# A change to a kernel

A Trainium2 kernel in raw Bass. Each change is traced through the code before it is run; then its result is given, and at the end why.

## The inputs

From the reference program:

~~~python
D_MODEL = 1024
BATCH = 1
SEQ = 256
DEPTH = 1
D_MIX = 2 * D_MODEL
EPS = 1e-6
NEG_INF = -1e30
ATT_WIDTH = D_MIX // 4
ATT_HEAD_DIM = 64
ATT_HEADS = ATT_WIDTH // ATT_HEAD_DIM
MOBA_BLOCK = 256
MOBA_TOPK = 3
MOBA_Q_CHUNK = 32
SSM_WIDTH = D_MIX // 2
SSM_HEAD_DIM = 64
SSM_HEADS = SSM_WIDTH // SSM_HEAD_DIM
SSM_GROUPS = 2
SSM_STATE = 128
SSM_CONV = 4
SSM_CHUNK = 128
SSM_CONV_DIM = SSM_WIDTH + 2 * SSM_GROUPS * SSM_STATE
MLSTM_WIDTH = D_MIX // 4
MLSTM_HEAD_DIM = 128
MLSTM_HEADS = MLSTM_WIDTH // MLSTM_HEAD_DIM
MLSTM_CONV = 4
MLSTM_CHUNK = 128
FFN_HIDDEN = 11 * D_MODEL // 4
FFN_CONV = 3
PROJ_SIZES = (ATT_WIDTH, ATT_WIDTH, ATT_WIDTH,
              SSM_WIDTH, SSM_CONV_DIM, SSM_HEADS,
              2 * MLSTM_WIDTH, MLSTM_WIDTH, MLSTM_WIDTH,
              MLSTM_HEADS, MLSTM_HEADS)
P_IN = sum(PROJ_SIZES)
kernel_name = "hybrid_moba_ssd_mlstm_convglu"
~~~

The reference program's inputs, by name, type and shape:

~~~text
x: float32 [1, 256, 1024]
norm1_w: float32 [1, 1024]
w_in: float32 [1, 1024, 6168]
q_norm_w: float32 [1, 64]
k_norm_w: float32 [1, 64]
ssm_conv_w: float32 [1, 4, 1536]
ssm_conv_b: float32 [1, 1536]
ssm_dt_bias: float32 [1, 16]
ssm_a_log: float32 [1, 16]
ssm_d: float32 [1, 16]
ssm_norm_w: float32 [1, 1024]
mlstm_conv_w: float32 [1, 4, 1024]
mlstm_conv_b: float32 [1, 1024]
mlstm_i_bias: float32 [1, 4]
mlstm_f_bias: float32 [1, 4]
mlstm_norm_w: float32 [1, 512]
w_out: float32 [1, 2048, 1024]
norm2_w: float32 [1, 1024]
ffn_w_up: float32 [1, 1024, 5632]
ffn_conv_w: float32 [1, 3, 2816]
ffn_conv_b: float32 [1, 2816]
ffn_w_down: float32 [1, 2816, 1024]
~~~

## The kernel

This version passes the check below. Parts that the changes do not touch are left out, as marked.

~~~python
from contextlib import ExitStack
import concourse.bass as bass
from concourse import mybir
F32 = mybir.dt.float32
F32R = mybir.dt.float32r
ACT = mybir.ActivationFunctionType
ALU = mybir.AluOpType
AX = mybir.AxisListType
P = 128
EPS = 1e-6
NEG = -1e30
def columns(D, SH):
    AW, SW = D // 2, D
    MW = D // 2
# ... lines 15 to 21 left out
    GC = 512
# ... lines 23 to 25 left out
def build(nc, A, out):
    _, T, D = A["x"].shape
    NT = T // P
    KD = D // P
    AW, DH = D // 2, 64
    AH = AW // DH
    SW = D
    SH, NG = SW // 64, 2
    MW = D // 2
    MH = MW // P
    FH = A["w_down"].shape[0] * 2
    FC = FH // P
    FJ = FC // 2
    GC = 512
# ... lines 40 to 42 left out
    assert (T, D, SH, AH, MH) == (256, 1024, 16, 8, 4) and FC % 2 == 0 and FJ % 2 == 1
    GROUPS, _, _ = columns(D, SH)
# ... lines 45 to 50 left out
    with ExitStack() as ctx:
        def sb(name, shape, dt=F32):
            return ctx.enter_context(nc.sbuf_tensor(name, shape, dt))
        def sem(name):
            return ctx.enter_context(nc.semaphore(name))
        x_pad = sb("x_pad", [P, NT, D + 1])
        x_sb = x_pad[:, :, 0:D]
        w_b = sb("w_b", [P, KD + NR * 2048])
        wraw = w_b[:, KD:].rearrange("p (r n) -> p r n", r=NR)
        n1 = w_b[:, 0:KD]
        whi = sb("whi", [P, NR, 2048], F32R)
        wlo = sb("wlo", [P, NR, 2048], F32R)
        hT = sb("hT", [P, KD, 2, T], F32R)
# ... lines 64 to 66 left out
        xn = sb("xn", [P, NT, D])
        yT = xn[:, :, :].rearrange("p a n -> p (a n)").rearrange("p (c t) -> p c t", c=KD)
        stat = sb("stat", [P, 40])
        par = sb("par", [P, P + 4 * FC + 2 + 4 + KD])
        ident = sb("ident", [P, P])
# ... lines 72 to 75 left out
        rdiag = sb("rdiag", [P, NT, P])
# ... lines 77 to 94 left out
        w24 = seg_b[:, 2 * P:2 * P + KD * 68].rearrange("p (k n) -> p k n", k=KD)
# ... lines 96 to 101 left out
        szT = sz_b[:, :].rearrange("p (c t) -> p c t", c=KD)
# ... lines 103 to 108 left out
        Cst = xw_b[:, 512:512 + MH * VA].rearrange("p (h e) -> p h e", h=MH)
        EL = xw_b[:, 0:1024].rearrange("p (c l) -> p c l", c=KD)
        Wm_b = sb("Wm_b", [P, NT * MH * VA])
        Wm = Wm_b[:, 0:1024].rearrange("p (h c t) -> p h c t", h=MH, c=NT)
        w24hi, w24lo = (m[:, :, :].rearrange("p c t -> p (c t)")[:, 0:KD * 68].rearrange("p (k n) -> p k n", k=KD)
                        for m in (mixT_hi, mixT_lo))
        nu = Wm_b[:, :].rearrange("p (c h e) -> p c h e", c=NT, h=MH)
        st_b = sb("st_b", [P, 1024])
        Sst = st_b[:, :].rearrange("p (g n) -> p g n", g=NG)
        sw = st_b[:, :].rearrange("p (c h t) -> p c h t", c=NT, h=MH)
        low = st_b[:, :].rearrange("p (h j t) -> p h j t", h=2, j=2)
        gv = mqkT[:, 0:4, :].rearrange("p (h j) t -> p h j t", h=2)
        cb_b = sb("cb_b", [P, 512])
        cbT = cb_b[:, :].rearrange("p (g c l) -> p g c l", g=NG, c=NT)
        glu = cb_b[:, :].rearrange("p (i t) -> p i t", i=2)
        btok = sb("btok", [P, NG, P])
        gT_hi = mixT_hi[:, 0:4, :].rearrange("p (a i) t -> p a i t", a=2)
        gT_lo = mixT_lo[:, 0:4, :].rearrange("p (a i) t -> p a i t", a=2)
        pj = [ctx.enter_context(nc.psum_tensor(f"pj{i}", [P, 1024], F32)) for i in range(2)]
# ... lines 128 to 134 stand in the diff
            return ap.rearrange("p (b h) e -> p b h e", b=2)[:, :, :, 0:P + 1]
        C_DT, C_LD, C_DTE = (0, 16), (32, 48), 80
        C_G, C_ENM, C_WI = (96, 100), (104, 108), 112
        _, p_n2, p_scw, p_scb, p_mcw, p_mcb, p_mn, p_sn = 0, 8, 16, 64, 76, 108, 116, 120
        p_fcw, p_fcb, p_qn = P, P + 3 * FC, P + 4 * FC
        p_b3 = p_qn + 2
# ... lines 141 to 147 stand in the diff
            seg_exp seg_masked mt_ready y_ps y_added
            kt_ps ktok_ready sc_ps sw_ready cst_ps cst_copied num0_ps nu_part int1_ps int1_done num1_ps
            h_ready mnorm_sq mnorm_ssq mnorm_rt ml_rows mlT_ps mlT_hi mlT_lo
            qk_sq qk_ms qk_rt qk_rows qkT_ps qk_normed s_ps p_masked p_exp p_scaled pT_ps pT_copied o_ps att_hi att_lo
            yg_ready yg_sq yg_sum yg_ssq yg_ms yg_rt yg_r ssmT_hi ssmT_lo x2_att x2_g0
            x2_ps x2_ready ssq2 ms2 rt2 r2_ready rdiag_ready rbc_ps rbc_ready h2_ps h2_hi h2_lo gscaled
            low_copied summed gbase gtap gconv gact gprod ghi glo tail_added last_ps res_ready out_done""".split()
        s = type("Signals", (), {name: sem(name) for name in names})
        wdma = [s.wdma0, s.wdma1, s.wdma2]
        w0_in = [s.w0_in0, s.w0_in1, s.w0_in2, s.w0_in2]
        ld_rows = nc.dram_tensor("ld_rows", [1, SH * T], F32)
        m_rows_d = nc.dram_tensor("m_rows_d", [1, MH * T], F32)
        block = ctx.enter_context(nc.Block())
        def in_unit(u):
            return A["w_in"][(u - 1) * P:u * P, :]
        def out_unit(i):
            return A["w_out"][i * P:(i + 1) * P, :]
        def up_unit(j, half):
# ... lines 166 to 178 left out
        def high(h, part):
            return pj[h][:, :].rearrange("p (j x) -> p j x", j=2)[:, :, part * T:(part + 1) * T]
        TAIL = [(0, 0, 512), (0, 512, 512), (1, 0, 512), (1, 512, 256), (1, 768, 256)]
        def tail_home(k):
            t, at, n = TAIL[k]
            return mx[t][:, at:at + n] if k < 3 else pj[k - 3][:, 0:n]
# ... lines 185 to 190 left out
        def lo_ready(eng, u):
            if isinstance(u, int) and u == 0:
                eng.wait_ge(s.w0_lo, 4)
            elif isinstance(u, int) and u == 1:
                eng.wait_ge(s.w1_lo, 4)
# ... lines 196 to 203 left out
        @block.sync
        def _(sp):
# ... lines 206 to 220 left out
            def spread_el():
                sp.wait_ge(s.st_ps, 1)
                for a in range(2):
                    rows = ld_rows.ap().rearrange("o (c a t) -> o c a t", a=2, t=T)[:, :, a, P:T]
                    sp.dma_start(EL[64 * a:64 * a + 64, :, :], rows.to_broadcast([64, KD, P])).then_inc(s.el_spread, 16)
            rows_jobs = {8: [(keep_rows, ())], 9: [(spread_m, ())], 10: [(spread_ld, (0,)), (spread_ld, (1,))],
                         15: [(spread_el, ())], 18: [(spread_ld, (2,))], 20: [(spread_ld, (3,))]}
            sp.dma_start(x_sb[:, 0, :], A["x"][0, 0:P, :]).then_inc(s.x_in0, 16)
            sp.dma_start(x_sb[:, 1, :], A["x"][0, P:T, :]).then_inc(s.x_in1, 16)
            sp.dma_start(w_b[:, 0:KD + 512], A["w0a"][:, :]).then_inc(s.w0_in0, 16)
            sp.dma_start(w_b[:, KD + 512:KD + 1024], A["w0b"][:, :]).then_inc(s.w0_in1, 16)
            sp.dma_start(w_b[:, KD + 1024:KD + 2048], A["w0c"][:, :]).then_inc(s.w0_in2, 16)
            sp.dma_start(w24, A["w24"].rearrange("p (k n) -> p k n", k=KD)).then_inc(s.w24_in, 16)
# ... lines 234 to 257 left out
            sp.dma_start(out[0, 0:P, :], x_sb[:, 0, :]).then_inc(s.out_done, 16)
            for k in (2, 3, 4):
                t, at, n = TAIL[k]
                sp.wait_ge(s.res_ready, k + 1)
                sp.dma_start(out[0, P:T, at:at + n], x_sb[:, t, at:at + n]).then_inc(s.out_done, 16)
            sp.wait_ge(s.out_done, 16 * 4)
        NCONST = 9
        @block.gpsimd
        def _(pool):
            n = [0]
            def const(ins):
                n[0] += 1
                ins.then_inc(s.consts, 1)
                pool.wait_ge(s.consts, n[0])
            const(pool.memset(ones[:, :], 1.0))
            const(pool.memset(x_pad[:, :, D:D + 1], (EPS * D) ** 0.5))
            const(pool.memset(ident[:, :], 0.0))
            const(pool.affine_select(out=ident[:, :], in_=ident[:, :], compare_op=ALU.not_equal, fill=1.0, base=0,
                                     pattern=[[-1, P]], channel_multiplier=1))
            const(pool.memset(vaug[:, :, :, P:VA], 1.0))
            const(pool.memset(cmask[:, :], 0.0))
            const(pool.affine_select(out=cmask[:, 0:P], in_=cmask[:, 0:P], compare_op=ALU.is_ge, fill=NEG, base=0,
                                     pattern=[[-1, P]], channel_multiplier=1))
            const(pool.affine_select(out=cmask[:, P:384], in_=cmask[:, P:384], compare_op=ALU.is_ge, fill=NEG, base=P,
# ... lines 282 to 287 stand in the diff
            pool.wait_ge(s.w0_lo, 4)
            nc.gpsimd.tensor_tensor(w24lo, w24, w24hi.bitcast(F32), ALU.subtract).then_inc(s.w24_lo, 1)
            def split(u):
                pool.wait_ge(s.hi_done, hi_count(u))
                nc.gpsimd.tensor_tensor(wlo[:, u % NR, :], wraw[:, u % NR, :], whi[:, u % NR, :].bitcast(F32),
                                        ALU.subtract).then_inc(s.lo_pool, 1)
            for u in POOL_UNITS:
                if u < 10:
                    split(u)
            pool.wait_ge(s.w_exp, MH * NT)
            wv = Wm_b[:, 0:1024].rearrange("p (a t) -> p a t", t=P)
            pool.affine_select(out=wv, in_=wv, compare_op=ALU.is_ge, fill=0.0, base=0,
                               pattern=[[0, MH * NT], [1, P]], channel_multiplier=-1).then_inc(s.w_sel, 1)
            for u in POOL_UNITS:
                if 10 <= u < 13:
                    split(u)
            for j in range(4):
                pool.wait_ge(s.seg_exp, 4 * NT * (j + 1))
# ... lines 306 to 311 left out
        @block.scalar
        def _(act):
# ... lines 314 to 320 left out
            def row_norm(ready, ssq, ms, rt, col, between=None):
                for t in range(NT):
# ... lines 323 to 325 left out
                    nc.scalar.activation(junk, x_sb[:, t, :], ACT.Square,
                                         accum_out=stat[:, col + t:col + t + 1]).then_inc(ssq, 1)
                    act.wait_ge(ms, t + 1)
                    r = stat[:, col + 2 + t:col + 3 + t]
                    nc.scalar.activation(r, r, ACT.Sqrt).then_inc(rt, 1)
            def transposed_hi(ps_sem, hi_sem, dst, pcol, banks, only=None):
                for b in range(banks) if only is None else [only]:
                    act.wait_ge(ps_sem, b + 1)
                    for i in range(2):
                        c = 2 * b + i
                        nc.scalar.activation(dst[:, c, :], bank[b][:, i * T:(i + 1) * T], ACT.Copy,
                                             scale=par[:, pcol + c:pcol + c + 1]).then_inc(hi_sem, 1)
# ... lines 338 to 342 left out
            def conv_base(g, b):
# ... lines 344 to 346 left out
                for i in range(2):
                    w, bias = conv_params(g, b, i, 3)
                    k = 2 * b + i
                    nc.scalar.activation(acc[:, b, i, :], pj[g % 2][:, k * T:(k + 1) * T], ACT.Identity,
                                         bias=par[:, bias:bias + 1], scale=par[:, w:w + 1]).then_inc(s.conv_base, 1)
# ... lines 352 to 355 left out
            def rows_softplus():
# ... lines 357 to 359 left out
                nc.scalar.activation(r_e, r_e, ACT.Exp, scale=-1.0).then_inc(s.rows_e, 1)
# ... lines 361 to 363 left out
            def rows_exps():
                act.wait_ge(s.rows_mx, 1)
                nc.scalar.activation(r_dec[:, 0:P], ld[:, 0:P], ACT.Exp, bias=ld[:, P - 1:P], scale=-1.0).then_inc(s.rows_ex, 1)
                nc.scalar.activation(r_enm, r_enm, ACT.Exp, scale=-1.0).then_inc(s.rows_ex, 1)
                nc.scalar.activation(r_wi[:, P:T], mrow[:, P:T], ACT.Exp, bias=mstart[:, 0:1], scale=-1.0).then_inc(s.rows_ex, 1)
            def w_exp():
                act.wait_ge(s.mb_spread, 16)
                act.wait_ge(s.cols_ready, 3)
                for h in range(MH):
                    for c in range(NT):
                        nc.scalar.activation(Wm[:, h, c, :], Wm[:, h, c, :], ACT.Exp, scale=-1.0,
# ... lines 375 to 391 left out
            def mv_copy():
                group_computed(G_MV)
                nc.scalar.copy(vaug[:, :, :, 0:P],
                               pj[G_MV % 2][:, :].rearrange("p (c h d) -> p c h d", c=NT, h=MH)).then_inc(s.mv_ready, 1)
# ... lines 396 to 401 left out
            def qk_square(g):
                group_computed(g)
                nc.scalar.activation(qk_rows[:, g - G_AQ, :], pj[g % 2][:, :], ACT.Square).then_inc(s.qk_sq, 1)
# ... lines 405 to 408 left out
            def qk_evac(i):
                act.wait_ge(s.qkT_ps, i + 1)
                nc.scalar.activation(qkT[:, 4 * i:4 * i + 4, :], mx[0][:, :].rearrange("p (c t) -> p c t", c=4), ACT.Copy,
                                     scale=par[:, p_qn + i:p_qn + i + 1]).then_inc(s.qk_normed, 1)
            def av_copy():
                group_computed(G_AV)
                nc.scalar.copy(v_att, pj[G_AV % 2][:, :].rearrange("p (c n) -> p c n", c=NT)).then_inc(s.av_ready, 1)
            def mo_evac():
                group_computed(G_MO)
                nc.scalar.activation(so, pj[G_MO % 2][:, :].rearrange("p (c n) -> p c n", c=NT), ACT.Sigmoid).then_inc(s.mo_ready, 1)
# ... lines 419 to 422 left out
            def z_evac(i, rows=(0, 1)):
                group_computed(G_Z + i)
                for c in rows:
                    nc.scalar.activation(szT[:, 4 * i + 2 * c:4 * i + 2 * c + 2, :],
                                         pj[(G_Z + i) % 2][:, c * 512:(c + 1) * 512].rearrange("p (b t) -> p b t", b=2),
                                         ACT.Silu).then_inc(s.z_ready, 1)
            def p_exp(h):
                act.wait_ge(s.p_masked, h + 1)
                for t, (a, b) in enumerate(((0, P), (P, 384))):
                    nc.scalar.activation(pr[:, h % 5, a:b], pr[:, h % 5, a:b], ACT.Exp, scale=SCALE_A,
# ... lines 433 to 441 left out
            def m_norm(c):
# ... lines 443 to 446 left out
                nc.scalar.activation(stat[:, 8 + 4 * c:12 + 4 * c], stat[:, 8 + 4 * c:12 + 4 * c], ACT.Sqrt).then_inc(s.mnorm_rt, 1)
# ... lines 448 to 450 left out
            def y_hi(g):
                for c in range(4 * g, 4 * g + 4):
                    nc.scalar.activation(hT_hi[:, c, :], yT[:, c, :], ACT.Copy, scale=par[:, p_sn + c:p_sn + c + 1]).then_inc(s.ssmT_hi, 1)
            def y_root():
                act.wait_ge(s.yg_ms, 1)
                nc.scalar.activation(stat[:, 20:24], stat[:, 20:24], ACT.Sqrt).then_inc(s.yg_rt, 1)
# ... lines 457 to 503 left out
            at(23, att_hi, 1)
            at(23, pT_copy, 5)
            at(23, exp_table)
            at(23, p_exp, 6)
            at(23, p_exp, 7)
            at(23, transposed_hi, s.mlT_ps, s.mlT_hi, mixT_hi[:, 4:8, :], p_mn, 2)
            first_at(25, att_hi, 2)
            first_at(27, att_hi, 3)
            first_at(24, pT_copy, 6)
            at(24, pT_copy, 7)
            for g in range(NG):
                at(25, y_square, g)
                at(26 + g, y_hi, g)
            at(28, y_root)
            def piece_hi(u, k):
                if u == 0:
                    act.wait_ge(w0_in[k], 16)
                else:
                    act.wait_ge(s.wdma1, 16)
# ... lines 523 to 529 stand in the diff
            def root_of_mean(t, ready, done, other):
                act.wait_ge(ready, 16)
                nc.scalar.activation(junk[:, 0:D // 2 + 1], x_pad[:, t, D // 2:D + 1], ACT.Square,
                                     accum_out=stat[:, 4 + t:5 + t]).then_inc(done, 1)
                act.wait_ge(done, 1)
                act.wait_ge(other, 1)
                nc.scalar.activation(stat[:, 2 + t:3 + t], stat[:, 4 + t:5 + t], ACT.Sqrt, bias=stat[:, t:t + 1],
# ... lines 537 to 560 stand in the diff
                    job(*args)
                split(u + 2)
                for job, args in jobs.get(u, []):
                    job(*args)
            def x2_square(half, t):
                act.wait_ge(s.x2_ready, 2 * half + t + 1)
                cs = slice(half * 512, (half + 1) * 512)
                nc.scalar.activation(xn[:, t, cs], x_sb[:, t, cs], ACT.Square,
                                     accum_out=stat[:, 32 + 2 * half + t:33 + 2 * half + t]).then_inc(s.ssq2, 1)
            def x2_hi(half):
                for b in (2 * half, 2 * half + 1):
                    act.wait_ge(s.h2_ps, b + 1)
                    for i in range(2):
                        c = 2 * b + i
                        nc.scalar.activation(hT_hi[:, c, :], bank[b][:, i * T:(i + 1) * T], ACT.Copy,
                                             scale=par[:, p_n2 + c:p_n2 + c + 1]).then_inc(s.h2_hi, 1)
            split(U_FFN + 1)
            x2_square(0, 0)
            x2_square(0, 1)
# ... lines 580 to 583 left out
            nc.scalar.activation(stat[:, 36:38], stat[:, 36:38], ACT.Sqrt).then_inc(s.rt2, 1)
# ... lines 585 to 588 left out
            def gate_base(i, b):
                act.wait_ge(s.gscaled, i + 1)
                for k in range(2):
                    nc.scalar.activation(acc[:, 0, k, :], gr[:, k, :], ACT.Identity,
                                         bias=par[:, bass.ds(i * 2 + (p_fcb + k), 1)],
                                         scale=par[:, bass.ds(i * 2 + (p_fcw + 2 * FC + k), 1)]).then_inc(s.gbase, 1)
            def last_gate(i, b):
                for k in range(2):
# ... lines 597 to 599 left out
                    nc.scalar.activation(acc[:, 0, k, :], gr[:, k, :], ACT.Identity,
                                         bias=par[:, p_fcb + 2 * i + k:p_fcb + 2 * i + k + 1],
                                         scale=par[:, p_fcw + 2 * FC + 2 * i + k:p_fcw + 2 * FC + 2 * i + k + 1]).then_inc(s.gbase, 1)
# ... lines 603 to 634 left out
        @block.vector
        def _(dve):
# ... lines 637 to 642 left out
            def link(ins):
                mark(ins)
                settled()
# ... lines 646 to 655 left out
            def row_norm(ssq, ms, rt, rows, col, before=None):
                for t in range(NT):
                    if before:
                        before(t)
                    r = stat[:, col + 2 + t:col + 3 + t]
                    dve.wait_ge(ssq, t + 1)
                    nc.vector.tensor_scalar(r, stat[:, col + t:col + t + 1], 1.0 / D, EPS, ALU.mult, ALU.add).then_inc(ms, 1)
                    dve.wait_ge(rt, t + 1)
                    link(nc.vector.reciprocal(r, r))
                    nc.vector.tensor_scalar(xn[:, t, :], x_sb[:, t, :], r, None, ALU.mult).then_inc(rows, 1)
# ... lines 666 to 673 left out
            def rows_softplus():
                dve.wait_ge(s.small_ps, 1)
                mark(nc.vector.tensor_scalar(r_u[:, 0, :], bank[0][0:16, 0:T], bias3[0:16, 0:1], None, ALU.add))
                link(nc.vector.tensor_scalar(r_u[:, 1, :], bank[0][32:48, 0:T], -1.0, None, ALU.mult))
                mark(nc.vector.tensor_scalar(r_u[0:4, 1, :], r_u[0:4, 1, :], bias3[0:4, 1:2], None, ALU.subtract))
                link(nc.vector.tensor_scalar(r_li, bank[0][64:68, 0:T], bias3[64:68, 2:3], None, ALU.add))
# ... lines 680 to 683 left out
                link(nc.vector.scalar_tensor_tensor(out=r_e, in0=r_v, scalar=1.0, in1=r_e, op0=ALU.subtract, op1=ALU.subtract))
                dve.wait_ge(s.rows_l, 1)
                link(nc.vector.tensor_tensor(r_l, r_l, r_e, ALU.subtract))
                link(nc.vector.scalar_tensor_tensor(out=r_u, in0=r_u, scalar=0.0, in1=r_l, op0=ALU.max, op1=ALU.add))
            def rows_scans():
                dve.wait_ge(s.expa_r, 1)
                link(nc.vector.tensor_scalar(r_dta, r_u[:, 0, :], expa[:, 0:1], -1.0, ALU.mult, ALU.mult))
                for c in range(NT):
                    q = slice(c * P, (c + 1) * P)
# ... lines 693 to 695 left out
                link(nc.vector.tensor_tensor(r_g, r_li, r_cumf, ALU.subtract))
                link(nc.vector.tensor_tensor_scan(mrow[:, 0:P], ones[0:4, :], r_g[:, 0:P], 0.0, ALU.mult, ALU.max))
                link(nc.vector.tensor_tensor(mstart[:, :], r_cumf[:, P - 1:P], mrow[:, P - 1:P], ALU.add))
                link(nc.vector.tensor_tensor_scan(mrow[:, P:T], ones[0:4, :], r_g[:, P:T], mstart[:, 0:1], ALU.mult, ALU.max))
# ... lines 700 to 708 left out
            def conv_taps(g, b):
                dve.wait_ge(s.conv_base, 4 * g + 2 * b + 2)
                for back in (1, 2, 3):
                    for i in range(2):
# ... lines 713 to 715 left out
                        ins = nc.vector.scalar_tensor_tensor(out=acc[:, b, i, back:T], in0=pj[g % 2][:, k * T:(k + 1) * T - back],
# ... lines 717 to 724 left out
            def xs_evac(c, half):
                dve.wait_ge(s.xs_ps, 2 * c + half + 1)
                ps = bank[2 * c + half].rearrange("p (h d) -> p h d", h=8)
                cs = slice(half * GC, (half + 1) * GC)
                def of(ap):
                    return ap.rearrange("p (h d) -> p h d", h=8)
                if c == 0:
                    nc.vector.tensor_tensor(of(xw_b[:, cs]), ps, heads(cols[:, C_DTE + 8 * half:C_DTE + 8 * half + 8], 64), ALU.mult)
                d = C_DT[c] + 8 * half
                nc.vector.tensor_tensor(of(xdt[:, c, cs]), ps, heads(cols[:, d:d + 8], 64), ALU.mult).then_inc(s.xs_done, 1)
# ... lines 735 to 779 left out
            def m_rows(c):
                dve.wait_ge(s.nu_part, c + 1)
                den = stat[:, 24 + 4 * c:28 + 4 * c]
                raw = nu[:, c, :, P:P + 1].rearrange("p h o -> p (h o)")
                link(nc.vector.scalar_tensor_tensor(out=den, in0=raw, scalar=-1.0, in1=raw, op0=ALU.mult, op1=ALU.max))
                link(nc.vector.tensor_tensor(den, den, cols[:, C_ENM[c]:C_ENM[c] + 4], ALU.max))
                link(nc.vector.reciprocal(den, den))
                nv = nu[:, c, :, 0:P]
                nc.vector.tensor_tensor(nv, nv, heads(den, P), ALU.mult).then_inc(s.h_ready, 1)
            def m_ssq(c):
                dve.wait_ge(s.mnorm_sq, c + 1)
                st = stat[:, 8 + 4 * c:12 + 4 * c]
                link(nc.vector.tensor_reduce(st, junk[:, c * 512:(c + 1) * 512].rearrange("p (h d) -> p h d", h=MH), AX.X, ALU.add))
                nc.vector.tensor_scalar(st, st, 1.0 / P, EPS, ALU.mult, ALU.add).then_inc(s.mnorm_ssq, 1)
            def m_gate(c):
                dve.wait_ge(s.mnorm_rt, c + 1)
                dve.wait_ge(s.mo_ready, 1)
                st = stat[:, 8 + 4 * c:12 + 4 * c]
                link(nc.vector.reciprocal(st, st))
                nv = nu[:, c, :, 0:P]
                link(nc.vector.tensor_tensor(nv, nv, heads(st, P), ALU.mult))
                nc.vector.tensor_tensor(nv, nv, so[:, c, :].rearrange("p (h d) -> p h d", h=MH), ALU.mult).then_inc(s.ml_rows, 1)
            def qk_ssq(i):
                dve.wait_ge(s.qk_sq, i + 1)
                r = sums2[:, i, :]
                link(nc.vector.tensor_reduce(r, qk_rows[:, i, :].rearrange("p (a d) -> p a d", d=DH), AX.X, ALU.add))
                nc.vector.tensor_scalar(r, r, 1.0 / DH, EPS, ALU.mult, ALU.add).then_inc(s.qk_ms, 1)
            def qk_scale(i):
                dve.wait_ge(s.qk_rt, i + 1)
                r = sums2[:, i, :]
                link(nc.vector.reciprocal(r, r))
                nc.vector.tensor_tensor(qk_rows[:, i, :].rearrange("p (a d) -> p a d", d=DH),
                                        pj[(G_AQ + i) % 2][:, :].rearrange("p (a d) -> p a d", d=DH), heads(r, DH),
                                        ALU.mult).then_inc(s.qk_rows, 1)
            def p_mask(h):
# ... lines 815 to 820 left out
                link(nc.vector.tensor_tensor(p, bank[h % 2][:, 0:384], cmask[:, :], ALU.add))
                mark(nc.vector.tensor_reduce(sums[:, h, 0:1], p[:, 0:P], AX.X, ALU.max))
                link(nc.vector.tensor_reduce(sums[:, h, 1:2], p[:, P:384], AX.X, ALU.max))
                nc.vector.tensor_scalar(sums[:, h, 2:4], sums[:, h, 0:2], -SCALE_A, None, ALU.mult).then_inc(s.p_masked, 1)
            def p_scale(h):
                dve.wait_ge(s.p_exp, 2 * h + 2)
                link(nc.vector.reciprocal(sums[:, h, 6:8], sums[:, h, 4:6]))
# ... lines 828 to 839 left out
            def y_sum(g):
                dve.wait_ge(s.yg_sq, g + 1)
                q = 4 * g
                link(nc.vector.tensor_tensor(szT[:, q:q + 2, :], szT[:, q:q + 2, :], szT[:, q + 2:q + 4, :], ALU.add))
# ... lines 844 to 849 left out
            def y_ms():
                dve.wait_ge(s.yg_ssq, 1)
                nc.vector.tensor_scalar(stat[:, 20:24], bank[0][:, 0:4], 1.0 / GC, EPS, ALU.mult, ALU.add).then_inc(s.yg_ms, 1)
            def y_inverse():
                dve.wait_ge(s.yg_rt, 1)
                nc.vector.reciprocal(stat[:, 20:24], stat[:, 20:24]).then_inc(s.yg_r, 1)
            def add_att():
                dve.wait_ge(s.unit_done, U_OUT + 4)
                for t in range(NT):
                    nc.vector.tensor_tensor(x_sb[:, t, :], x_sb[:, t, :], pj[t][:, :], ALU.add).then_inc(s.x2_att, 1)
            def add_ssm():
                dve.wait_ge(s.unit_done, U_OUT + 6)
                dve.wait_ge(s.yg_r, 1)
                for t in range(NT):
                    dve.wait_ge(s.x2_att, t + 1)
                    nc.vector.scalar_tensor_tensor(out=x_sb[:, t, :], in0=mx[t][:, :], scalar=stat[:, 20 + 2 * t:21 + 2 * t],
                                                   in1=x_sb[:, t, :], op0=ALU.mult, op1=ALU.add).then_inc(s.x2_g0, 1)
# ... lines 867 to 915 left out
            at(23, p_scale, 6)
            at(23, p_scale, 7)
            at(23, transposed_lo, s.mlT_hi, s.mlT_lo, mixT_hi[:, 4:8, :], mixT_lo[:, 4:8, :], p_mn, 2)
            for g in range(NG):
                at(24, y_gate, g)
                at(25, y_sum, g)
                if g == 1:
                    at(27, y_ms)
                at(26 + g, y_lo, g)
            at(28, add_att)
            at(29, y_inverse)
            at(30, add_ssm)
            def piece_lo(u, k):
                cs = slice(k * 512, (k + 1) * 512)
                if u == 0 and k == 0:
                    dve.wait_ge(s.w0_first, 1)
                else:
                    dve.wait_ge((s.w0_hi, s.w1_hi)[u], k + u)
# ... lines 934 to 967 stand in the diff
                h_lo(c)
            for k in range(4):
                piece_lo(1, k)
            dve.wait_ge(s.par_in, 16)
            for u in range(U_FFN - 1):
                for job, args in first_jobs.get(u, []):
                    job(*args)
                split(u + 2)
                for job, args in jobs.get(u, []):
                    job(*args)
            def add_mix(half, t):
                if half and t:
                    dve.wait_ge(s.unit_done, U_FFN)
                else:
                    dve.wait_ge(s.x2_ps, 2 * half + t + 1)
                cs = slice(half * 512, (half + 1) * 512)
                dve.wait_ge(s.x2_g0, t + 1)
                nc.vector.scalar_tensor_tensor(out=x_sb[:, t, cs], in0=pj[t][:, cs], scalar=stat[:, 21 + 2 * t:22 + 2 * t],
                                               in1=x_sb[:, t, cs], op0=ALU.mult, op1=ALU.add).then_inc(s.x2_ready, 1)
# ... lines 987 to 994 left out
            def x2_ms():
                dve.wait_ge(s.ssq2, 4)
                link(nc.vector.tensor_tensor(stat[:, 36:38], stat[:, 32:34], stat[:, 34:36], ALU.add))
                nc.vector.tensor_scalar(stat[:, 36:38], stat[:, 36:38], 1.0 / D, EPS, ALU.mult, ALU.add).then_inc(s.ms2, 1)
            def x2_root():
                dve.wait_ge(s.rt2, 1)
                nc.vector.reciprocal(stat[:, 38:40], stat[:, 36:38]).then_inc(s.r2_ready, 1)
                dve.wait_ge(s.r2_ready, 1)
                for t in range(NT):
                    nc.vector.tensor_scalar(rdiag[:, t, :], ident[:, :], stat[:, 38 + t:39 + t], None, ALU.mult).then_inc(s.rdiag_ready, 1)
# ... lines 1005 to 1083 left out
            def add_out(src, k):
                t, at, n = TAIL[k]
                rows = x_sb[:, t, at:at + n]
                return nc.vector.scalar_tensor_tensor(out=rows, in0=src, scalar=stat[:, 38 + t:39 + t], in1=rows, op0=ALU.mult, op1=ALU.add)
            dve.wait_ge(s.unit_done, U_FFN + 3 * FJ - 1)
            nc.vector.scalar_tensor_tensor(out=x_sb[:, 1, 512:1024], in0=mx[1][:, 512:1024], scalar=stat[:, 39:40], in1=x_sb[:, 1, 512:1024],
# ... lines 1090 to 1095 left out
        @block.tensor
        def _(pe):
# ... lines 1098 to 1102 left out
            def channels_first(ps, slot, half, turned=None, pieces=None, between=None):
                for k in range(4):
# ... lines 1105 to 1111 left out
                    for c in range(4):
                        w = slice(k * 512 + c * P, k * 512 + (c + 1) * P)
                        ins = products(ps[:, c * T:(c + 1) * T], whi[:, slot, w], wlo[:, slot, w], hT_hi[:, kk, :], hT_lo[:, kk, :],
                                       kk == 0 and c % 2 == 0, kk == KD - 1, shared=True)
                return ins
            def tokens_first(ps, slot, half):
                for k in range(4):
                    kk = half * 4 + k
                    w = slice(k * 512, (k + 1) * 512)
                    for t in range(NT):
                        q = slice(t * P, (t + 1) * P)
                        ins = products(ps[:, t * 512:(t + 1) * 512], hT_hi[:, kk, q], hT_lo[:, kk, q],
                                       whi[:, slot, w], wlo[:, slot, w], kk == 0, kk == KD - 1)
                return ins
            def rows_times_pair(dst, a_hi, a_lo, slot, first, last, ready=None, z_read=False, ffn=False):
                for k in range(2):
                    if ready:
                        ready(k)
                    for t in range(NT):
                        if z_read and k == 0:
                            pe.wait_ge(s.z_ready, NT * (t + 1))
                        q = slice(t * P, (t + 1) * P)
                        for half in range(2):
                            w = slice(k * 1024 + half * 512, k * 1024 + (half + 1) * 512)
                            ins = products(dst[t][:, half * 512:(half + 1) * 512], a_hi[k][:, q], a_lo[k][:, q],
                                           whi[:, slot, w], wlo[:, slot, w], first and k == 0, last and k == 1 and (not ffn or t == half == 1))
                return ins
            def transpose(dst, src, k=P):
                return nc.tensor.transpose(dst, src, ident[0:k, 0:k])
            def mm(dst, a, b, start=True, stop=True):
                return nc.tensor.matmul(dst, a, b, start=start, stop=stop)
            def turn_rows(rows_sem, ps_sem):
                for t in range(NT):
                    pe.wait_ge(rows_sem, t + 1)
                    for c in range(KD):
# ... lines 1147 to 1169 stand in the diff
                    else:
                        pe.wait_ge(s.w0_hi, k)
# ... lines 1172 to 1180 stand in the diff
                                         start=False, stop=False, skip_group_check=True)
                    pe.wait_ge(s.lo_T, k + 1)
                    for c in range(4):
                        ins = nc.tensor.matmul(ps[:, c * T:(c + 1) * T], whi[:, 0, k * 512 + c * P:k * 512 + (c + 1) * P], hT_lo[:, k, :],
                                               start=False, stop=False, skip_group_check=True)
                return ins
            def small_proj():
                pe.wait_ge(s.w24_lo, 1)
                pe.wait_ge(s.lo_T, 5)
                for k in range(KD):
                    pe.wait_ge(s.lo_T, k + 1)
                    ins = products(bank[0][0:68, 0:T], w24hi[:, k, :], w24lo[:, k, :],
                                   hT_hi[:, k, :], hT_lo[:, k, :], k == 0, k == KD - 1)
                ins.then_inc(s.small_ps, 1)
            def cols_turn():
                pe.wait_ge(s.rows_sc, 1)
                pe.wait_ge(s.rows_ex, 3)
                lo, hi = slice(0, P), slice(P, T)
# ... lines 1199 to 1213 left out
            def bc():
                pe.wait_ge(s.conv_act, 6)
                pe.wait_ge(s.xs_done, 2)
                for g in range(NG):
                    for c in range(NT):
                        q = slice(c * P, (c + 1) * P)
                        k = 2 * g + c
                        ins = mm(bank[0][:, k * P:(k + 1) * P], xbcT[:, 8 + g, q], xbcT[:, 10 + g, q])
# ... lines 1222 to 1225 left out
            def state():
                pe.wait_ge(s.bc_copied, 2)
                pe.wait_ge(s.xs_done, 4)
                mm(bank[2], btok[:, 0, :], xw_b[:, 0:GC])
                mm(bank[3][:, 0:3 * P], btok[:, 1, :], xw_b[:, GC:GC + 3 * P])
                mm(bank[3][:, 3 * P:GC], btok[:, 1, :], xw_b[:, GC + 3 * P:2 * GC]).then_inc(s.st_ps, 1)
            def inter():
                pe.wait_ge(s.st_copied, 1)
                for g in range(NG):
                    for i in range(4):
                        ins = mm(bank[2 + g][:, i * P:(i + 1) * P], Sst[:, g, i * P:(i + 1) * P], xbcT[:, 10 + g, P:T])
                ins.then_inc(s.inter_ps, 1)
            def y_out(j):
# ... lines 1239 to 1245 left out
                for c in range(NT):
                    for h in range(4):
                        hh = 4 * j + h
                        rows = slice(64 * (h % 2), 64 * (h % 2) + 64)
                        ins = mm(bank[2][rows, h // 2 * T + c * P:h // 2 * T + (c + 1) * P], xdt[:, c, hh * 64:(hh + 1) * 64],
# ... lines 1251 to 1258 left out
            def scores(c):
# ... lines 1260 to 1264 left out
                q = slice(c * P, (c + 1) * P)
                for h in range(MH):
                    ins = mm(bank[3][:, h * P:(h + 1) * P], mqkT[:, 4 + h, q], mqkT[:, h, q])
                ins.then_inc(s.sc_ps, 1)
            def four_mm(lhs, rhs, signal, home=1):
                for h in range(MH):
                    ins = mm(mx[home][:, (h // 2) * 512 + (h % 2) * VA:(h // 2) * 512 + (h % 2) * VA + P + 1], lhs(h), rhs(h))
# ... lines 1272 to 1297 left out
            def s_out(h):
# ... lines 1299 to 1301 left out
                hp = slice(64 * (h % 2), 64 * (h % 2) + 64)
                q, k = qkT[hp, h // 2, :], qkT[hp, 4 + h // 2, :]
                mm(bank[h % 2][:, 0:P], q[:, 0:P], k[:, 0:P])
                mm(bank[h % 2][:, P:384], q[:, P:T], k).then_inc(s.s_ps, 1)
# ... lines 1306 to 1314 left out
            def o_out(h):
# ... lines 1316 to 1320 left out
                mm(o[:, 0:T], v_att[:, 0, 64 * h:64 * h + 64], pT[:, h % 4, 0:T], True, False)
                mm(o[:, P:T], v_att[:, 1, 64 * h:64 * h + 64], pT[:, h % 4, T:384], False, True).then_inc(s.o_ps, 1)
# ... lines 1323 to 1330 left out
            def y_ssq():
                pe.wait_ge(s.yg_sum, NG)
                pe.wait_ge(s.mlT_lo, MH)
                for t in range(NT):
                    for g in range(NG):
                        ins = mm(bank[0][:, 2 * t + g:2 * t + g + 1], szT[:, 4 * g, t * P:(t + 1) * P], ones[:, 0:1])
# ... lines 1337 to 1356 left out
            at(17, qk_turn, 1)
            for r in range(2):
                at(18 + r, s_out, 2 * r)
                at(18 + r, s_out, 2 * r + 1)
            for r in range(5):
                if r < 4:
                    at(21 + r, pT_out, 2 * r)
                if r == 0:
                    at(21, s_out, 4)
                    at(21, s_out, 5)
                if r > 0:
                    at(26 if r == 4 else 21 + r, o_out, 2 * r - 2)
                    at(26 if r == 4 else 21 + r, o_out, 2 * r - 1)
                if r < 4:
                    at(21 + r, pT_out, 2 * r + 1)
                if r == 1:
                    at(22, s_out, 6)
                    at(22, s_out, 7)
# ... lines 1375 to 1381 stand in the diff
            read_by = [(s.conv_done, 2 * g + 2) for g in range(NCONV)] + [
                (s.mv_ready, 1), (s.qk_rows, 1), (s.qk_rows, 2), (s.mo_ready, 1), (s.av_ready, 1)]
            for u in range(U_OUT):
                g, half = divmod(u, 2)
                if half == 0 and g >= 2:
                    pe.wait_ge(*read_by[g - 2])
                if u >= 2:
                    lo_ready(pe, u)
                kind = channels_first if g < NCONV or g >= G_Z else tokens_first
                if u == 0:
                    first_unit(pj[0]).then_inc(s.unit_done, 1)
                elif u == 1:
                    channels_first(pj[0], u, half, s.lo_T, s.w1_lo).then_inc(s.unit_done, 1)
                else:
                    kind(pj[g % 2], u % NR, half).then_inc(s.unit_done, 1)
                for job, args in jobs.get(u, []):
                    job(*args)
            def mix(kc):
# ... lines 1400 to 1410 left out
            for i, kc in enumerate(OUT_PAIRS[:-1]):
# ... lines 1412 to 1419 left out
                rows_times_pair(mx if 4 <= i < 6 else pj, [a for a, _ in parts], [b for _, b in parts], u % NR, i in (0, 4, 6), i in (3, 5),
# ... lines 1421 to 1423 left out
            def last_pair(half, t):
                kc, u = OUT_PAIRS[-1], U_FFN - 1
                for k in range(2):
                    a_hi, a_lo = mix(kc + k)
                    w = slice(k * 1024 + half * 512, k * 1024 + (half + 1) * 512)
                    ins = products(pj[t][:, half * 512:(half + 1) * 512], a_hi[:, t * P:(t + 1) * P], a_lo[:, t * P:(t + 1) * P],
                                   whi[:, u % NR, w], wlo[:, u % NR, w], False, k == 1)
                return ins
            def x2_turn(half):
                for t in range(NT):
                    pe.wait_ge(s.x2_ready, 2 * half + t + 1)
                    for c in range(4 * half, 4 * half + 4):
                        ins = transpose(bank[c // 2][:, (c % 2) * T + t * P:(c % 2) * T + (t + 1) * P], x_sb[:, t, c * P:(c + 1) * P])
                        if t == NT - 1 and c % 2:
                            ins.then_inc(s.h2_ps, 1)
            def spread_r():
                pe.wait_ge(s.rdiag_ready, NT)
                for t in range(NT):
                    ins = mm(bank[0][:, t * P:(t + 1) * P], ones[:, :], rdiag[:, t, :])
# ... lines 1443 to 1457 left out
            def up(h, slot, ks, turned=None):
                for k in ks:
                    if turned:
                        pe.wait_ge(turned, k + 1)
                    for j in range(2):
                        w = slice(k * 256 + j * P, k * 256 + (j + 1) * P)
                        ps = pj[h][:, j * 512:(j + 1) * 512]
                        if k < KD - 1:
                            nc.tensor.matmul(ps, whi[:, slot, w], hT[:, k, :, :], start=k == 0, stop=False, skip_group_check=True)
                        ins = nc.tensor.matmul(ps[:, 0:T], wlo[:, slot, w], hT[:, k, 0, :], start=False, stop=False, skip_group_check=True)
                        if k == KD - 1:
# ... lines 1469 to 1472 left out
            first, rest = range(KD // 2), range(KD // 2, KD)
# ... lines 1474 to 1480 left out
            def step(i, b, first=False, last=False):
                for h in range(2):
                    pe.wait_ge(s.summed, i * 2 + (h + 1))
                    lo_ready(pe, step_unit(i, h))
                    up(h, step_slot(h), range(KD)).then_inc(s.unit_done, 1)
# ... lines 1486 to 1489 left out
            def tail(k, c):
                t, at, n = TAIL[k]
                q, w = slice(t * P, (t + 1) * P), slice(c * 1024 + at, c * 1024 + at + n)
# ... lines 1493 to 1504 left out
def laid_out(inputs):
    import numpy as np
    x = np.ascontiguousarray(inputs["x"])
    D = x.shape[2]
    KD = D // P
    SH = inputs["ssm_d"].shape[1]
    groups, o_dt, o_if = columns(D, SH)
# ... lines 1512 to 1514 left out
    FC = FH // P
# ... lines 1516 to 1519 left out
    w24 = np.zeros((P, KD, 68), np.float32)
    for c, n, o in ((0, SH, o_dt), (32, 4, o_if + 4), (64, 4, o_if)):
        w24[:, :, c:c + n] = w_in[:, o:o + n].reshape(KD, P, n).transpose(1, 0, 2)
    par = np.zeros((P, P + 4 * FC + 2 + 4 + KD), np.float32)
# ... lines 1524 to 1537 left out
    par[:, col:col + KD] = np.repeat(np.asarray(inputs["ssm_d"])[0], D // SH).reshape(KD, P).transpose(1, 0)
    w_rows = np.concatenate([rows_to_lines(w_in[:, o:o + 512], 4) for o in groups])
    return {
        "x": x,
        "w0a": np.concatenate([np.asarray(inputs["norm1_w"]).reshape(KD, P).transpose(1, 0), w_rows[0:P, 0:512]], axis=1),
# ... lines 1543 to 1545 left out
        "w24": w24.reshape(P, KD * 68),
        "par": par,
        "w_out": np.concatenate([rows_to_lines(w_out[kc * P:(kc + 2) * P, :], 2) for kc in OUT_PAIRS]),
        "w_up": np.concatenate([rows_to_lines(w, KD) for w in up]),
# ... lines 1550 to 1567 left out
~~~

## The check

Each version is built for the chip and then run in the instruction-level simulator with its race detector on. The run must end, and the outputs must be finite and agree with the reference within bounds. A version can fail by a data race, a semaphore race, a deadlock, NaN or inf, wrong values, a read of memory that it has not written, or a refusal by the build. The simulator fills memory that was never written with NaN and refuses most reads of bytes that still belong to an earlier tile.

## Change 1, to the kernel above

~~~diff
--- before.py
+++ after.py
@@ -128,7 +128,7 @@
         mx = [ctx.enter_context(nc.psum_tensor(f"mx{i}", [P, 1024], F32)) for i in range(2)]
         bank = [mx[0][:, 0:512], mx[0][:, 512:1024], mx[1][:, 0:512], mx[1][:, 512:1024]]
         def turned_home(c):
-            return bank[c % 4][:, c // 4 * T:(c // 4 + 1) * T]
+            return bank[c][:, 0:T] if c < 4 else pj[1][:, (c - 4) * T:(c - 3) * T]
         four_low, four = (m[:, :].rearrange("p (b x) -> p b x", b=2)[:, :, 0:2 * VA]
                           .rearrange("p b (h e) -> p b h e", e=VA)[:, :, :, 0:P + 1] for m in mx)
         def four_of(ap):
@@ -141,7 +141,7 @@
         p_D = p_b3 + 4
         bias3 = par[:, p_b3:p_b3 + 4]
         names = """x_in0 x_in1 par_in w24_in consts wdma0 wdma1 wdma2 hi_done lo_done lo_pool unit_done
-            w0_in0 w0_in1 w0_in2 w0_first w0_hi w0_lo w1_hi w1_lo ssq0_left ssq0_right ssq1_left ssq1_right rt1 xn_rows xn_act hT_ps hi_T lo_T w24_hi w24_lo small_ps
+            w0_in0 w0_in1 w0_in2 w0_first w0_hi w0_lo w1_hi w1_lo ssq0_left ssq0_right ssq1_left ssq1_right root_inv diag0 diag1 rt1 xn_first xn_second hT_ps hi_T lo_T w24_hi w24_lo small_ps
             rows_abs rows_e rows_v rows_l expa_r rows_mx rows_kept mb_spread ldb_even ldb_odd rows_ex rows_sc cols_ps cols_ready
             w_exp w_sel vec conv_base conv_done conv_act mv_ready mo_ready av_ready z_ready
             xs_ps xs_done bc_ps bc_copied st_ps st_copied el_spread el_ready inter_ps inter_read inter_done
@@ -282,6 +282,8 @@
                                      pattern=[[-1, T]], channel_multiplier=1))
             const(pool.memset(mrow[:, :], 0.0))
             assert n[0] == NCONST
+            pool.wait_ge(s.root_inv, 1)
+            nc.gpsimd.tensor_scalar(rdiag[:, 0, :], ident[:, :], stat[:, 2:3], None, ALU.mult).then_inc(s.diag0, 1)
             pool.wait_ge(s.w0_in0, 16)
             pool.tensor_copy(whi[:, 0, 0:512], wraw[:, 0, 0:512]).then_inc(s.w0_first, 1)
             pool.wait_ge(s.w24_hi, 1)
@@ -523,7 +525,7 @@
                 cs = slice(k * 512, (k + 1) * 512)
                 nc.scalar.copy(whi[:, u, cs], wraw[:, u, cs]).then_inc((s.w0_hi, s.w1_hi)[u], 1)
             def h_hi(c):
-                act.wait_ge(s.hT_ps, c + 1)
+                act.wait_ge(s.hT_ps, c + 1 if c < 4 else KD)
                 nc.scalar.activation(hT_hi[:, c, :], turned_home(c), ACT.Copy, scale=n1[:, c:c + 1]).then_inc(s.hi_T, 1)
             nc.scalar.preload_act_table(ACT.Sqrt)
             act.wait_ge(s.consts, 2)
@@ -537,24 +539,21 @@
                                      scale=1.0 / D).then_inc(s.rt1, 1)
             root_of_mean(0, s.x_in0, s.ssq0_right, s.ssq0_left)
             root_of_mean(1, s.x_in1, s.ssq1_right, s.ssq1_left)
+            act.wait_ge(s.root_inv, 1)
+            nc.scalar.activation(xn[:, 0, D // 2:D], x_sb[:, 0, D // 2:D], ACT.Copy, scale=stat[:, 2:3]).then_inc(s.xn_first, 1)
             act.wait_ge(s.w0_in0, 16)
             h_hi(0)
             h_hi(1)
             piece_hi(0, 1)
-            act.wait_ge(s.xn_rows, 1)
-            nc.scalar.activation(xn[:, 0, D // 2:D], x_sb[:, 0, D // 2:D], ACT.Copy, scale=stat[:, 2:3]).then_inc(s.xn_act, 1)
+            h_hi(2)
             piece_hi(0, 2)
-            h_hi(2)
             h_hi(3)
             piece_hi(0, 3)
             act.wait_ge(s.w24_in, 16)
             nc.scalar.copy(w24hi, w24).then_inc(s.w24_hi, 1)
-            h_hi(4)
-            h_hi(5)
-            piece_hi(1, 0)
-            h_hi(6)
-            h_hi(7)
-            for k in (1, 2, 3):
+            for c in range(4, KD):
+                h_hi(c)
+            for k in range(4):
                 piece_hi(1, k)
             for u in range(U_FFN - 1):
                 for job, args in first_jobs.get(u, []):
@@ -934,34 +933,28 @@
                 nc.vector.tensor_tensor(wlo[:, u, cs], wraw[:, u, cs], whi[:, u, cs].bitcast(F32),
                                         ALU.subtract).then_inc((s.w0_lo, s.w1_lo)[u], 1)
             def h_lo(c):
-                dve.wait_ge(s.hi_T, c + 1)
+                dve.wait_ge(s.hi_T, c + 1 if c < 4 else (c | 1) + 1)
                 nc.vector.scalar_tensor_tensor(out=hT_lo[:, c, :], in0=turned_home(c), scalar=n1[:, c:c + 1],
                                                in1=hT_hi[:, c, :].bitcast(F32), op0=ALU.mult, op1=ALU.subtract).then_inc(s.lo_T, 1)
-            def x_scale(t, cs):
-                nc.vector.tensor_scalar(xn[:, t, cs], x_sb[:, t, cs], stat[:, 2 + t:3 + t], None, ALU.mult).then_inc(s.xn_rows, 1)
             left, right = slice(0, D // 2), slice(D // 2, D)
-            block, others = slice(0, P), slice(P, D // 2)
             def part_of_mean(t, ready, done):
                 dve.wait_ge(ready, 16)
                 nc.vector.scalar_tensor_tensor(out=xn[:, t, left], in0=x_sb[:, t, left], scalar=1.0 / D, in1=x_sb[:, t, left], op0=ALU.mult,
                                                op1=ALU.mult, accum_out=stat[:, t:t + 1]).then_inc(done, 1)
             def inverse_root(t):
                 dve.wait_ge(s.rt1, t + 1)
-                link(nc.vector.reciprocal(stat[:, 2 + t:3 + t], stat[:, 2 + t:3 + t]))
+                nc.vector.reciprocal(stat[:, 2 + t:3 + t], stat[:, 2 + t:3 + t]).then_inc(s.root_inv, 1)
+            dve.wait_ge(s.consts, 4)
             part_of_mean(0, s.x_in0, s.ssq0_left)
             inverse_root(0)
-            x_scale(0, block)
             part_of_mean(1, s.x_in1, s.ssq1_left)
-            x_scale(0, others)
             inverse_root(1)
-            x_scale(1, block)
-            x_scale(1, others)
+            dve.wait_ge(s.root_inv, 2)
+            nc.vector.tensor_scalar(rdiag[:, 1, :], ident[:, :], stat[:, 3:4], None, ALU.mult).then_inc(s.diag1, 1)
             piece_lo(0, 0)
             h_lo(0)
-            x_scale(1, right)
-            piece_lo(0, 1)
-            h_lo(1)
-            for k in (2, 3):
+            nc.vector.tensor_scalar(xn[:, 1, right], x_sb[:, 1, right], stat[:, 3:4], None, ALU.mult).then_inc(s.xn_second, 1)
+            for k in (1, 2, 3):
                 piece_lo(0, k)
                 h_lo(k)
             for c in range(4, KD):
@@ -1147,23 +1140,27 @@
                         ins = transpose(bank[c // 2][:, (c % 2) * T + t * P:(c % 2) * T + (t + 1) * P], xn[:, t, c * P:(c + 1) * P])
                         if t == NT - 1 and c % 2:
                             ins.then_inc(ps_sem, 1)
-            def turn_block(t, c):
-                return transpose(turned_home(c)[:, t * P:(t + 1) * P], xn[:, t, c * P:(c + 1) * P])
+            def turn_scaled(t, c):
+                return mm(turned_home(c)[:, t * P:(t + 1) * P], x_sb[:, t, c * P:(c + 1) * P], rdiag[:, t, :])
             def turn_first():
-                for t in range(NT):
-                    for c in range(4):
-                        pe.wait_ge(s.xn_rows, 2 * t + (2 if c else 1))
-                        ins = turn_block(t, c)
-                        if t == NT - 1:
-                            ins.then_inc(s.hT_ps, 1)
-            def turn_more(c):
-                pe.wait_ge(s.xn_act, 1)
-                pe.wait_ge(s.xn_rows, 5)
-                pe.wait_ge(s.lo_T, c - 3)
-                turn_block(0, c)
-                turn_block(1, c).then_inc(s.hT_ps, 1)
+                pe.wait_ge(s.diag0, 1)
+                for c in range(4):
+                    turn_scaled(0, c)
+                pe.wait_ge(s.diag1, 1)
+                for c in range(4):
+                    turn_scaled(1, c).then_inc(s.hT_ps, 1)
+                pe.wait_ge(s.xn_first, 1)
+                turn_right(0)
+            def turn_right(t):
+                for c in range(4, KD):
+                    ins = transpose(turned_home(c)[:, t * P:(t + 1) * P], xn[:, t, c * P:(c + 1) * P])
+                    if t == NT - 1:
+                        ins.then_inc(s.hT_ps, 1)
             def first_unit(ps):
                 for k in range(4):
+                    if k == 1:
+                        pe.wait_ge(s.xn_second, 1)
+                        turn_right(1)
                     pe.wait_ge(s.hi_T, k + 1)
                     if k == 0:
                         pe.wait_ge(s.w0_first, 1)
@@ -1172,9 +1169,6 @@
                     for c in range(4):
                         nc.tensor.matmul(ps[:, c * T:(c + 1) * T], whi[:, 0, k * 512 + c * P:k * 512 + (c + 1) * P], hT_hi[:, k, :],
                                          start=k == 0 and c % 2 == 0, stop=False, skip_group_check=True)
-                    if k >= 2:
-                        turn_more(2 * k)
-                        turn_more(2 * k + 1)
                     pe.wait_ge(s.w0_lo, k + 1)
                     for c in range(4):
                         nc.tensor.matmul(ps[:, c * T:(c + 1) * T], wlo[:, 0, k * 512 + c * P:k * 512 + (c + 1) * P], hT_hi[:, k, :],
@@ -1375,7 +1369,7 @@
             at(23, ml_turn)
             at(26, y_ssq)
             pe.wait_ge(s.consts, 1)
-            for _ in range(16):
+            for _ in range(12):
                 mm(bank[3][:, 0:P], ones[:, :], ones[:, :])
             pe.wait_ge(s.consts, 4)
             turn_first()
~~~

### Trace

1. The hunks in order.
 - `turned_home(c)`: c<4 goes to `bank[c][:, 0:T]`, c>=4 to `pj[1]` columns (c-4)*256.
 - `names`: adds root_inv, diag0, diag1, xn_first, xn_second; drops xn_rows, xn_act.
 - Pool: waits root_inv>=1, writes `rdiag[:, 0, :]`, increments diag0.
 - `h_hi`: waits hT_ps c+1, or 8 for c>=4.
 - Scalar: the scale of `xn[:, 0, 512:1024]` moves before `h_hi(0)`; pieces are reordered.
 - Vector: root_inv increments, `rdiag[:, 1, :]`, the `xn[:, 1, right]` scale, new waits in `h_lo`.
 - Tensor: `turn_scaled` as a matmul against a diagonal, `turn_right`, and 12 warm-up matmuls in place of 16.

2. Turn by matmul. `mm(turned_home(c)[...], x_sb[:, t, c*P:(c+1)*P], rdiag[:, t, :])` computes lhsT.T @ rhs, that is x-block transposed times diag(r): element [ch, tok] = x[tok, ch]*r[tok]. This equals the transpose of the scaled rows. Both operands are F32, start partition 0, output 128 columns. The maths agrees.

3. PSUM flags. Does `start=True` for t=1 spoil t=0 in the same bank? Each matmul is a complete group. `bank[c]` columns 0:128 are finished before 128:256 is started, and the Trainium skill's PSUM page says first_mm clears bits, not data. Nothing accumulates there, so data stays.
 For c>=4, `turned_home(4)` and `(5)` share bank 0 of `pj[1]`, and 6, 7 share its bank 1. These are transposes, none accumulates. `first_unit(pj[0])` accumulates in `pj[0]`, which is a different tensor with its own two banks, so its open groups are untouched.

4. Engine collisions on banks 0..3. PE writes `bank[c]` for t=1 and increments hT_ps per c. Scalar's `h_hi(0)` waits hT_ps>=1, when only bank 0 is complete; PE then writes bank 1, never bank 0. `h_lo(c)` waits hi_T c+1, so after the scalar read of bank c. For c=1, scalar reads bank 1 while vector reads bank 0: different banks. The first four increments are all hT_ps, from PE in order: 1..4.

5. Collisions in `pj[1]`. `turn_right(0)` writes all four regions without increments; `turn_right(1)` adds four, reaching hT_ps 8. `h_hi(c>=4)` waits for 8, so every PE write into `pj[1]` is over. `h_lo(4)` waits `(4|1)+1` = 6: both c=4 and c=5 scalar reads of bank 0 done. `h_lo(5)` waits 6; `h_lo(6)`, `h_lo(7)` wait 8. While scalar reads bank 1 (c=6,7), vector reads bank 0. Clean.
 When does PE next write `pj[1]`? Group 1 starts at u=2: `if half == 0 and g >= 2` gives no wait for g=1. Unit 1, `channels_first(pj[0], u, half, s.lo_T, s.w1_lo)`, passes `turned` as s.lo_T with kk=4..7; its body lines are omitted, but `small_proj` shows the pattern `pe.wait_ge(s.lo_T, k + 1)`, and `up` uses `turned` as k+1. The parameter naming implies lo_T>=8 before unit 2, since unit 1 cannot multiply hT_lo[7] otherwise. Thus `pj[1]` has been read by both engines.

6. Bank reuse by `small_proj` into bank 0: it waits lo_T>=5, formerly needed for c=4 in bank 0. Now c=0 lives there and lo_T>=1 is enough. Warm-up matmuls write `bank[3][:, 0:P]`, then `turn_scaled(0, 3)` writes the same on the same queue in order; the count 12 has no semaphore.

7. Diagonals. Pool: `pool.wait_ge(s.root_inv, 1)`, then reads ident and `stat[:, 2:3]`. Ident was made by const 3 and 4, each followed by a pool wait on consts, so it is visible across cores. The operation is SBUF to SBUF tensor_scalar with a [P,1] pointer, legal on GpSimd. Vector: `dve.wait_ge(s.consts, 4)` guards ident; `dve.wait_ge(s.root_inv, 2)` guards stat[:, 3].
 Could root_inv>=1 be met by the wrong increment? Both increments come from vector in order: reciprocal(0), part_of_mean(1), reciprocal(1); the second waits rt1>=2. Scalar's second root waits for `ssq1_left`, issued after reciprocal(0) on the same queue. Does completion of reciprocal(0) precede? Vector is a strict FIFO engine whose next operation starts after the pipe drains, per the skill. The value 1 can only come from reciprocal(0).

8. Removed `link`: the link marked and settled the vector reciprocal. `link` also counts s.vec; its other uses rest on a Python counter, so dropping two calls changes later values consistently if `mark` counts, as the name suggests (lines omitted). Reader of stat 2: pool and scalar, both waiting root_inv>=1. Readers of stat 3: vector, after root_inv>=2. Reciprocal in place reads rt's write, after rt1.

9. Deadlock trial. Scalar: root_of_mean(0), root_of_mean(1), then root_inv>=1. Vector: mean(0), reciprocal(0) on rt1>=1, mean(1), reciprocal(1) on rt1>=2. No circle. Pool now waits root_inv before `w0_first`; vector's `piece_lo(0,0)` waits w0_first after reciprocal(1): forward only. consts before root_inv are unconditional; scalar waits consts 2, vector 4, and pool reaches 9 unaided.
 PE: diag0, diag1, xn_first (scalar, after root_inv), then turn_right(0), k=0: hi_T>=1, w0_first, w0_lo>=1, lo_T>=1. Then k=1 waits xn_second, issued on vector after `h_lo(0)`, which needs hi_T>=1 only. `turn_right(1)`, then hi_T>=2 by scalar `h_hi(1)` on hT_ps>=2, already there. w0_hi>=k: k=1 after piece_hi(0,1), which follows h_hi(1). k=2: hi_T 3, w0_hi 2. Vector `piece_lo(0,1)` waits w0_hi>=1, `h_lo(1)` hi_T>=2. Forward all along. Scalar's w24 copy precedes h_hi(4); it waits w24_in, a DMA.

10. The w24hi alias: `w24hi` lies in mixT_hi, untouched here. Pool's w24_lo waits w24_hi and w0_lo>=4, as in the context. Vector's piece_lo(1,k) waits w1_hi>=k+1; scalar does these after all h_hi. Unit 1 waits on w1_lo. No circle, since vector's h_lo(4..7) needs hi_T only.

11. xn overlaps. Vector's part_of_mean writes `xn[:, t, left]` as scrap; the scaled right halves lie in 512:1024. `turn_right` reads c=4..7, columns 512:1024: t=0 from scalar under xn_first, t=1 from vector under xn_second. Does anything else write xn early? `yT` aliases xn in far later jobs, which depend on the first units. The left scrap is never read.
 x_sb read by PE: x_in0 and x_in1 landed, transitively through diag0 (root_inv from rt1, both halves waited) and diag1.

12. rdiag reuse: the later x2_root writes rdiag after the whole mix, long after turn_scaled was read. The 72-partition or quadrant rule on vector: all operands start at partition 0. Does rdiag share storage? `rdiag = sb("rdiag", [P, NT, P])` is its own tensor.

13. Precision: an F32 matmul against a diagonal gives a single non-zero product per output, the other terms being zero times finite x. Formerly vector multiplied in fp32. x is finite. If the F32 matmul carries fp32 accuracy, as other F32 `mm` calls here rely on, values hold.
 `h_hi` reads PSUM and writes F32R, as before.

14. Leftover names: xn_rows and xn_act do not remain in the printed lines; `row_norm` takes its semaphores as arguments. The local `block` removed from the vector body had no other visible use there. Semaphores grow by three net.

15. Weighing. The riskiest new access is the PE write of `turned_home(4..7)` into `pj[1]` beside scalar and vector reads; `act.wait_ge(s.hT_ps, c + 1 if c < 4 else KD)` and the `(c | 1) + 1` wait close it. The remaining doubt is the omitted body of `channels_first`. The forecast is a pass.

Verdict before the run: it passes the check (chance of passing: 84 in 100).

### Result

The version passed the check. It also gave the right result on a Trainium2 chip.

## Why change 1 passed

A near version failed with a data race:

~~~text
PsumBankConflict: PSUM bank conflict (core 0): DVE READ(pj1) and the earlier Activation READ(pj1) both use PSUM bank 2, partitions 0-31, and nothing orders them: the earlier instruction is Activation instruction #15 and engine DVE is only synchronized with Activation instructions through #14.
Prior Instruction I-278 : ACT Activation wait:S[hT_ps]>=8 out=[dt.float32r@hT_set+2560:[[4096, 128], [1, 256]]] in=[dt.float32@pj1_set+256:[[1024, 128], [1, 256]], 0, dt.float32@w_b_set+5:[[6152, 128], [1, 1]], 0] func=ActivationFunctionType.Copy  update:S[hi_T]++1
[cut]
~~~

From that version to this one:

~~~diff
--- before.py
+++ after.py
@@ -934,5 +934,5 @@
                                         ALU.subtract).then_inc((s.w0_lo, s.w1_lo)[u], 1)
             def h_lo(c):
-                dve.wait_ge(s.hi_T, c + 1)
+                dve.wait_ge(s.hi_T, c + 1 if c < 4 else (c | 1) + 1)
                 nc.vector.scalar_tensor_tensor(out=hT_lo[:, c, :], in0=turned_home(c), scalar=n1[:, c:c + 1],
                                                in1=hT_hi[:, c, :].bitcast(F32), op0=ALU.mult, op1=ALU.subtract).then_inc(s.lo_T, 1)
~~~

The new homes put channel pairs in one PSUM bank: `pj[1][:, (c - 4) * T:(c - 3) * T]` with T = 256 gives c = 4, 5 the first 512 columns and c = 6, 7 the second. Scalar reads a home in `h_hi(c)`, vector reads the same home in `h_lo(c)`. With a wait of c + 1, vector could read c = 4 while scalar still read c = 5 in that bank.

The message shows this: the earlier access is the Activation read at `pj1_set+256`, scaled by `w_b_set+5`, so c = 5, and the DVE is synchronized only through Activation #14. The DVE read is likely `h_lo(4)`, which waited for 5. The line `dve.wait_ge(s.hi_T, c + 1 if c < 4 else (c | 1) + 1)` makes it 6 for c = 4, 5 and 8 for c = 6, 7, so both scalar reads of a bank precede the vector's.

PE is kept off by `act.wait_ge(s.hT_ps, c + 1 if c < 4 else KD)`: all eight turns end before the first read of `pj[1]`.

The rule is in the message and on the Trainium skill's PSUM page, which counts two reads by different engines in one bank and quadrant as a collision. In the old code c and c + 4 shared a bank, and `pe.wait_ge(s.lo_T, c - 3)` held the later turn until vector's earlier read was done.

The trace in hindsight. Step 5 decided it: waits of 6 and 8 in `h_lo`, and 8 in `h_hi`, match the homes in `pj[1]`.

Step 9's "hi_T>=2 by scalar `h_hi(1)`" holds, and so does "k=1 after piece_hi(0,1), which follows h_hi(1)", by scalar's queue order; no number is wrong. Step 14 says "Semaphores grow by three net": five names in, two out, so three. Step 12's "72-partition" rule does not exist in the code or a skill page; the operands start at partition 0, so nothing hangs on it. Step 7's "next operation starts after the pipe drains, per the skill" overstates the Trainium skill's VectorE page, which says that the drain is not a data-visibility fence and that a next operation that is not held starts earlier; the order of the two root_inv increments rests on the strict FIFO queue and the rt1>=2 wait instead.

Step 5 inferred the waits in `channels_first` and step 8 the body of `mark` from left-out lines. The passing run settles both for the simulator, and step 13's precision doubt; the chip's right result supports the latter.

To carry over. When a change moves per-channel PSUM homes so that two share a bank, check that each engine's wait covers every other engine's access to the whole bank, reads included, and not just its own columns.
